# A change to a kernel

A Trainium2 kernel in Tile. Each change is traced through the code before it is run; then its result is given, and at the end why.

## The inputs

From the reference program:

~~~python
D_MODEL = 1024
BATCH = 1
SEQ = 256
DEPTH = 2
GRID_W = 64
MEM_LEN = 256
HEAD_DIM = 64
Q_BLOCK = 128
ROPE_THETA = 10000.0
LN_EPS = 1e-5
RMS_EPS = 1e-6
NA_HEADS = 4
NA_ROWS = 8
NA_COLS = 16
GQA_HEADS = 8
GQA_KV_HEADS = 2
GQA_GROUP = GQA_HEADS // GQA_KV_HEADS
MLA_HEADS = 4
MLA_Q_RANK = 256
MLA_KV_RANK = 128
MLA_NOPE = 64
MLA_ROPE = 32
MLA_V = 64
N_BRANCH = 3
A_WIDTH = NA_HEADS * HEAD_DIM
B_WIDTH = GQA_HEADS * HEAD_DIM
C_WIDTH = MLA_HEADS * MLA_V
IN_SPLITS = (A_WIDTH, A_WIDTH, A_WIDTH,
             B_WIDTH, GQA_KV_HEADS * HEAD_DIM, GQA_KV_HEADS * HEAD_DIM,
             MLA_Q_RANK, MLA_KV_RANK, MLA_ROPE,
             N_BRANCH * D_MODEL)
IN_COLS = sum(IN_SPLITS)
MEM_HEADS = 4
MEM_HEAD_DIM = D_MODEL // MEM_HEADS
D_FF = ((8 * D_MODEL // 3 + 127) // 128) * 128
N_EXPERTS = 8
TOP_K = 2
N_DENSE = (DEPTH + 1) // 2
N_MOE = DEPTH // 2
ALPHA = (2 * DEPTH) ** 0.25
BETA = (8 * DEPTH) ** -0.25
ROT_DIM = HEAD_DIM // 4
ROPE_THETA_2 = 500000.0
def setup_inputs(seed=0):
    out = dict(first_inputs(seed))
    for name, value in second_inputs(seed + 1).items():
        if name != "x":
            out[name + "_2"] = value
    return out
def setup_inputs(seed=0):
    import zlib
    import numpy as np
    out = dict(_drawn_inputs(seed))
    spreads = {}
    factors = {'na_rpb': 2.678,
     'gqa_q_norm': 7.368,
     'gqa_k_norm': 7.962,
     'mla_q_norm': 4.23,
     'mla_kv_norm': 3.431,
     'qk_norm_g_2': 3.703,
     'diff_subln_g_2': 4.268}
    for name, (base, spread) in spreads.items():
        noise = np.random.default_rng([zlib.crc32(name.encode()), seed]).standard_normal(out[name].shape)
        drawn = base * np.exp(spread * noise) if base else spread * noise
        out[name] = jnp.asarray(drawn.astype(out[name].dtype))
    for name, factor in factors.items():
        out[name] = (out[name] * factor).astype(out[name].dtype)
    return out
~~~

## The kernel

This version passes the check below. Parts that the changes do not touch are left out, as marked.

~~~python
import math
from contextlib import ExitStack, nullcontext
import numpy as np
import concourse.bass as bass
import concourse.tile as tile
from concourse import mybir
from concourse.masks import make_identity
from concourse._compat import with_exitstack
F32 = mybir.dt.float32
F32R = mybir.dt.float32r
BF16 = mybir.dt.bfloat16
I32 = mybir.dt.int32
# ... lines 13 to 16 left out
P = 128
D = 1024
S = 256
KC = D // P
DEPTH = 2
DFF = 2816
FC = DFF // P
NEXP = 8
ALPHA = (2 * DEPTH) ** 0.25
LN_EPS = 1e-5
RMS_EPS = 1e-6
NEG = -1.0e30
GONE = -3.0e38
SLOTS = 128
RAW_BUFS = 7
SPLIT_BUFS = 8
TAIL = 8
AHEAD = 4
LEAD = 30
# ... lines 36 to 43 stand in the diff
    out = []
    rest = value
    for _ in range(parts):
        m, e = math.frexp(rest)
        part = math.ldexp(round(math.ldexp(m, bits)), e - bits)
        out.append(part)
        rest -= part
    return out
class _Net:
    def __init__(self, ctx, tc, d, out):
        self.tc, self.nc, self.d, self.out = tc, tc.nc, d, out
        pool = lambda n, b, **k: ctx.enter_context(tc.tile_pool(name=n, bufs=b, **k))
        self.wp = pool("wp", SPLIT_BUFS)
        self.tp = pool("tp", 2)
        self.cp = pool("cp", 1)
        self.gp = pool("gp", 2)
        self.pp = pool("pp", 5)
        self.qp = pool("qp", 3)
        self.sp = pool("sp", 32)
        self.bp = pool("bp", 2)
        self.pmm = pool("pmm", 4, space=PSUM)
# ... lines 65 to 70 stand in the diff
        self.ident = c.tile([P, P], F32, name="ident")
        make_identity(nc, self.ident)
        self.identb = c.tile([P, P], BF16, name="identb")
        nc.vector.tensor_copy(self.identb, self.ident)
    def const(self, name, shape, src):
        t = self.cp.tile([P] + list(shape), F32, name=name)
        self.nc.sync.dma_start(t, src)
        return t
    def load_consts(self):
        d, c, nc = self.d, self.cp, self.nc
        self.rope_b = self.const("rope_b", [2, 128], d["c_rope_b"].rearrange("(t p) c -> p t c", p=P))
        self.rope_c = self.const("rope_c", [2, 64], d["c_rope_c"].rearrange("(t p) c -> p t c", p=P))
        self.namask = self.const("namask", [64], d["c_namask"])
        self.flipm = self.const("flipm", [P], d["c_flip"])
        self.causal = self.const("causal", [P], d["c_causal"])
        self.row = self.const("row", [264], d["c_row"][0].partition_broadcast(P))
# ... lines 87 to 90 left out
    def ptile(self):
        return self.pp.tile([P, 640], F32, tag="p", name="p")
    def qtile(self):
        return self.qp.tile([P, 512], F32, tag="q", name="q")
    def mm(self):
        return self.pmm.tile([P, 512], F32, tag="mm", name="mm")
    def ps_s(self):
        return self.psS.tile([P, 512], F32, tag="S", name="pS")
    def ps_t(self):
        return self.psT.tile([P, 512], F32, tag="T", name="pT")
    def new_x(self):
        return (self.tp.tile([P, KC, S], F32R, tag="Th", name="Th"),
                self.tp.tile([P, KC, S], F32R, tag="Tl", name="Tl"))
    def big(self, dt=F32):
        return (self.cp.tile([P, 6144], dt, tag="G", name="G"), self.cp.tile([P, 5952], dt, tag="Z", name="Z"))
    def copy(self, out, in_):
        self.flip ^= 1
        if self.flip:
            self.nc.scalar.copy(out, in_)
        else:
            self.nc.vector.tensor_copy(out, in_)
    def unit(self, *pieces):
        n = sum(p.shape[2] for p in pieces)
        cuts = [sum(q.shape[2] for q in pieces[:i]) for i in range(len(pieces))]
        return self.split_unit(pieces[0].shape[1], n,
                               [(slice(None), slice(o, o + p.shape[2]), p) for o, p in zip(cuts, pieces)])
    def unit_rows(self, pieces):
        a = sum(p.shape[1] for p in pieces)
        cuts = [sum(q.shape[1] for q in pieces[:i]) for i in range(len(pieces))]
# ... lines 120 to 131 stand in the diff
                nc.vector.tensor_sub(lo, raw, hi.bitcast(F32))
        return hi, lo
    def behind_chain(self):
        if not self.chain:
            return nullcontext()
        self.ahead += 1
        return self.tc.issue_after(self.chain[0 if self.ahead <= AHEAD else -1][1])
    def mm3(self, ps, a, b, first, last):
        mm = self.nc.tensor.matmul
        mm(ps, a[0], b[0], start=first, stop=False)
        mm(ps, a[0], b[1], start=False, stop=False)
        mm(ps, a[1], b[0], start=False, stop=last)
    def proj(self, X, W, pieces, evac, toks=2):
        n = sum(b - a for a, b in pieces)
        per = 2 if n > 256 else 4
        units = [self.unit(*[W[k * P:(k + per) * P, a:b].rearrange("(k p) n -> p k n", p=P) for a, b in pieces])
                 for k in range(0, KC, per)]
        for t in range(toks):
            ps = self.mm()[:, :n]
            for k in range(KC):
                u = units[k // per]
                self.mm3(ps, (X[0][:, k, t * P:(t + 1) * P], X[1][:, k, t * P:(t + 1) * P]),
                         (u[0][:, k % per], u[1][:, k % per]), k == 0, k == KC - 1)
            evac(t, ps)
    def proj_t(self, X, W, c0, evac):
        us = [self.unit(W[k * P:(k + 4) * P, c0:c0 + 256].rearrange("(k p) n -> p k n", p=P)) for k in (0, 4)]
        ps = self.mm().rearrange("p (j s) -> p j s", j=2)
        for j in range(2):
            for k in range(KC):
                u, kk = us[k // 4], k % 4
                self.mm3(ps[:, j], (u[0][:, kk, j * P:(j + 1) * P], u[1][:, kk, j * P:(j + 1) * P]),
                         (X[0][:, k], X[1][:, k]), k == 0, k == KC - 1)
        evac(ps)
    def proj_acc(self, lhs, W, kc, fin):
        tail = min(TAIL, kc)
        self.chain, self.ahead = [], 0
        acc = [[self.ps_s(), self.ps_s()], None]
        acc[1] = [self.mm(), self.mm()]
        def step(u, k, t):
            a = lhs(k, t)
            for half in range(2):
                cs = slice(half * 512, (half + 1) * 512)
                self.mm3(acc[t][half], a, (u[0][:, 0, cs], u[1][:, 0, cs]), k == 0, k == kc - 1)
        def get(k):
            return self.unit(W[k * P:(k + 1) * P].rearrange("(k p) n -> p k n", p=P))
# ... lines 177 to 185 left out
    def split_out(self, ps, hi, lo, scale=None):
        nc = self.nc
        if scale is None:
            a = nc.scalar.copy(hi, ps)
            b = nc.vector.tensor_sub(lo, ps, hi.bitcast(F32))
        else:
            a = nc.scalar.activation(hi, ps, AF.Copy, scale=scale)
            b = nc.vector.scalar_tensor_tensor(lo, ps, scale, hi.bitcast(F32), ALU.mult, ALU.subtract)
        return a.ins, b.ins
    def transpose_split(self, srcs, hi, lo, scale=None):
        ps = self.ps_t()
        n = len(srcs)
        for j, s in enumerate(srcs):
            self.nc.tensor.transpose(ps[:, j * P:(j + 1) * P], s, self.ident)
        return self.split_out(ps[:, :n * P].rearrange("p (n s) -> p n s", n=n), hi, lo, scale)
    def to_x(self, src, t, X, scale=None):
        for g in range(2):
            sl = (slice(None), slice(4 * g, 4 * g + 4), slice(t * P, (t + 1) * P))
            last = self.transpose_split([src[:, (4 * g + j) * P:(4 * g + j + 1) * P] for j in range(4)],
                                        X[0][sl], X[1][sl], scale)
        return last
    def rsqrt(self, v, n):
# ... lines 208 to 210 left out
        nc.vector.tensor_scalar(y.bitcast(I32), y.bitcast(I32), -1, 0x5F3759DF, ALU.mult, ALU.add)
        nc.vector.tensor_scalar(m, v, -0.5, None, ALU.mult)
        for _ in range(3):
            if n == 1:
                nc.vector.scalar_tensor_tensor(t, y, m, y, ALU.mult, ALU.mult)
# ... lines 216 to 218 left out
            nc.vector.scalar_tensor_tensor(y, t, 1.5, y, ALU.add, ALU.mult)
        return y
    def bcast_row(self, src):
        t = self.gp.tile([P, D], F32, tag="gb", name="gb")
        self.nc.sync.dma_start(t, src.partition_broadcast(P))
        return t
    def layer_norm(self, halves, dst, g, b, sums):
        nc = self.nc
        nmu, ss, v = self.small(1), self.small(2), self.small(1)
        nc.vector.tensor_scalar(nmu, sums[:, 0:1], sums[:, 1:2], -1.0 / D, ALU.add, ALU.mult)
        for i in range(2):
            nc.scalar.activation(self.ptile()[:, :512], halves[i], AF.Square, bias=nmu, accum_out=ss[:, i:i + 1])
        for i in range(2):
            s = slice(i * 512, (i + 1) * 512)
            nc.vector.scalar_tensor_tensor(dst[:, s], halves[i], nmu, g[:, s], ALU.add, ALU.mult)
        nc.vector.tensor_scalar(v, ss[:, 0:1], ss[:, 1:2], 1.0 / D, ALU.add, ALU.mult)
        nc.vector.tensor_scalar(v, v, LN_EPS, None, ALU.add)
        r = self.rsqrt(v, 1)
        for i in range(2):
            s = slice(i * 512, (i + 1) * 512)
            nc.vector.scalar_tensor_tensor(dst[:, s], dst[:, s], r, b[:, s], ALU.mult, ALU.add)
    def post_norm(self, g, b, X):
        nc = self.nc
        def fin(t, acc):
            x = self.h[:, t]
            parts, sums = [], self.small(2)
            for i in range(2):
                s = slice(i * 512, (i + 1) * 512)
                parts.append(self.ptile()[:, :512])
                nc.vector.scalar_tensor_tensor(parts[i], x[:, s], ALPHA, acc[i], ALU.mult, ALU.add,
                                               accum_out=sums[:, i:i + 1])
            self.layer_norm(parts, x, g, b, sums)
            self.chain.append(self.to_x(x, t, X))
        return fin
    def rms_to_x(self, t, g, X):
# ... lines 254 to 256 left out
        for i in range(2):
            nc.scalar.activation(self.ptile()[:, :512], x[:, i * 512:(i + 1) * 512], AF.Square,
                                 scale=1.0 / 32.0, accum_out=ss[:, i:i + 1])
        nc.vector.scalar_tensor_tensor(v, ss[:, 0:1], RMS_EPS, ss[:, 1:2], ALU.add, ALU.add)
        r = self.rsqrt(v, 1)
        for i in range(2):
            xn = self.ptile()[:, :512]
            s = slice(i * 512, (i + 1) * 512)
            nc.vector.scalar_tensor_tensor(xn, x[:, s], r, g[:, s], ALU.mult, ALU.mult)
            sl = (slice(None), slice(4 * i, 4 * i + 4), slice(t * P, (t + 1) * P))
# ... lines 267 to 297 left out
    def probs_t(self, prob, causal):
        nc = self.nc
        ps = self.ps_t()
        if causal:
            blocks = [(0, 0), (0, 1), (1, 1)]
            src = [0, P, 2 * P]
        else:
            blocks = [(0, 0), (0, 1), (1, 0), (1, 1)]
            src = [0, 2 * P, P, 3 * P]
# ... lines 307 to 312 left out
    def pv(self, yps, pt, v, causal):
        mm = self.nc.tensor.matmul
# ... lines 315 to 319 left out
    def interleave(self, starts, fillers, first=0):
        fillers = list(fillers)
        for f in fillers[:first]:
            f()
        fillers = fillers[first:]
        done, finish = 0, None
        for i, s in enumerate(starts):
            nxt = s()
            upto = (i + 1) * len(fillers) // len(starts)
            for f in fillers[done:upto]:
                f()
            done = upto
            if finish:
                finish()
            finish = nxt
        finish()
    def attend_pair(self, heads, Y, chunk, causal, bias=None, add=None):
# ... lines 337 to 339 left out
        for j, (q, k, v) in enumerate(heads):
# ... lines 341 to 354 left out
            src = sc[:, :n]
            if add is not None:
                nc.vector.tensor_add(prob, src, add)
                src = prob
# ... lines 359 to 361 left out
        def finish():
            pts = [self.probs_t(prob, causal) for prob in probs]
            yps = self.ps_t()[:, :S]
# ... lines 365 to 368 left out
    def mixer1(self, l, X):
        nc, d = self.nc, self.d
        W = d["w_in"][l]
        G, Z = self.big()
# ... lines 373 to 377 left out
        qC = self.gp.tile([P, 4, S], F32, tag="gb", name="qC")
        kC = self.gp.tile([P, 4, S], F32, tag="gb", name="kC")
        gates = G.rearrange("p (c s) -> p c s", s=S)
        Y = self.new_x()
        gain = self.bp.tile([P, 640], F32, tag="gain", name="gain", bufs=1)
        tab = self.bp.tile([P, 2, 2, 128], F32, tag="tab", name="tab", bufs=1)
# ... lines 384 to 404 left out
        for t in range(2):
# ... lines 406 to 417 left out
            sl = (slice(None), slice(5, 8), slice(t * P, (t + 1) * P))
            self.transpose_split([stg[:, j * P:(j + 1) * P] for j in range(3)], Y[0][sl], Y[1][sl])
        zchunk(512, 1024)
        for i in range(2):
            self.proj_t(X, W, 256 * i,
                        lambda ps, i=i: nc.scalar.activation(qkA[:, 2 * i:2 * i + 2], ps, AF.Copy,
                                                             scale=1.0 if i else 0.125))
# ... lines 425 to 450 left out
        for t in range(2):
# ... lines 452 to 461 left out
            for i, (h0, nh) in enumerate(((0, 8), (8, 2))):
                hs = slice(h0, h0 + nh)
# ... lines 464 to 467 left out
            for kv in range(2):
                hs = slice(4 * kv, 4 * kv + 4)
# ... lines 470 to 498 left out
        def gate(j):
            self.proj_t(X, W, 1952 + 256 * j,
                        lambda ps: nc.scalar.activation(gates[:, 2 * j:2 * j + 2], ps, AF.Tanh, scale=0.5))
        order = [(pair_a, 0), (pair_a, 1), (pair_c, 0), (pair_c, 1)] + [(pair_b, c) for c in range(4)]
        self.interleave([lambda f=f, c=c: f(c) for f, c in order], [lambda j=j: gate(j) for j in range(12)], FIRST_1)
# ... lines 504 to 518 left out
        ps = self.ps_t()
# ... lines 520 to 526 left out
    def na_bias(self, l, h, t):
# ... lines 528 to 530 left out
        base = (l * 4 + h) * 15 * 127
        for r2 in range(2):
            r = 2 * t + r2
            src = bass.AP(rp.tensor, base + (7 - r) * 127, [[1, 64], [127, 4], [1, 64]])
# ... lines 535 to 537 left out
    def merge(self, Y, branches, gates):
# ... lines 539 to 541 left out
        for c in range(4):
            cs = slice(256 * c, 256 * c + 256)
# ... lines 544 to 567 left out
    def mem_prep(self):
        G = self.cp.tile([P, 6144], F32R, tag="G", name="G")
        M = tuple(G[:, o:o + 2048].rearrange("p (k s) -> p k s", k=KC) for o in (0, 2048))
        for t in range(2):
            for g in range(2):
                raw = self.ptile()[:, :512]
                self.nc.sync.dma_start(raw, self.d["mem"][0, t * P:(t + 1) * P, g * 512:(g + 1) * 512])
                sl = (slice(None), slice(4 * g, 4 * g + 4), slice(t * P, (t + 1) * P))
                self.transpose_split([raw[:, j * P:(j + 1) * P] for j in range(4)], M[0][sl], M[1][sl])
        return M
    def mem_kv(self, l, M):
        d = self.d
        Z = self.cp.tile([P, 5952], F32, tag="Z", name="Z")
        self.kM = Z[:, 0:2048].rearrange("p (k s) -> p k s", k=KC)
        self.vM = Z[:, 2048:4096].rearrange("p (t c) -> p t c", t=2)
        W = d["mem_wkv"][l]
        for u in range(4):
            self.proj_t(M, W, 256 * u, lambda ps, u=u: self.copy(self.kM[:, 2 * u:2 * u + 2], ps))
        for u in range(2):
            self.proj(M, W, [(1024 + 512 * u, 1536 + 512 * u)],
                      lambda t, ps, u=u: self.copy(self.vM[:, t, 512 * u:512 * u + 512], ps))
    def mem_attn(self, l, X):
        nc, d = self.nc, self.d
        Y = self.new_x()
        off = [0, S, 2 * S]
        qs = [self.gp.tile([P, 4, S], F32, tag="gb", name="qM") for _ in range(2)]
        for h in range(4):
            dst = qs[h // 2][:, 2 * (h % 2):2 * (h % 2) + 2]
            self.proj_t(X, d["mem_wq"][l], 256 * h,
                        lambda ps, dst=dst: nc.scalar.activation(dst, ps, AF.Copy, scale=1.0 / 16.0))
        for h in range(4):
            qM = qs[h // 2][:, 2 * (h % 2):2 * (h % 2) + 2]
            sc = self.ps_s()
            for t in range(2):
                for c in range(2):
                    nc.tensor.matmul(sc[:, t * S:(t + 1) * S], qM[:, c, t * P:(t + 1) * P],
                                     self.kM[:, 2 * h + c], start=c == 0, stop=c == 1)
            prob = self.ptile()[:, :512]
# ... lines 606 to 608 left out
            yps = self.ps_t().rearrange("p (c s) -> p c s", c=2)
            for c in range(2):
                co = h * 256 + c * P
                self.pv(yps[:, c], pt, lambda kc, co=co: self.vM[:, kc, co:co + P], False)
            self.split_out(yps, Y[0][:, 2 * h:2 * h + 2], Y[1][:, 2 * h:2 * h + 2])
        return Y
    def swiglu_act(self, pa, pg, th, s):
        nc = self.nc
        nc.vector.scalar_tensor_tensor(th, th, 1.0, pa, ALU.add, ALU.mult)
        nc.vector.scalar_tensor_tensor(s, th, 0.5, pg, ALU.mult, ALU.mult)
    def ffn(self, X, wa, wg, wd, fin):
        nc = self.nc
        hi, lo = (a[:, :FC * S].rearrange("p (k s) -> p k s", k=FC) for a in self.big(F32R))
        keep = {}
        def on_a(t, ps):
            th = self.ptile()[:, :512]
            nc.scalar.activation(th, ps.rearrange("p j s -> p (j s)") if t is None else ps, AF.Tanh, scale=0.5)
            keep[t] = (ps, th)
        for c0 in range(0, T_FROM, 512):
            def on_g(t, ps, c0=c0):
                pa, th = keep[t]
                s = self.ptile()[:, :512]
                self.swiglu_act(pa, ps, th, s)
                sl = (slice(None), slice(c0 // P, c0 // P + 4), slice(t * P, (t + 1) * P))
                self.transpose_split([s[:, j * P:(j + 1) * P] for j in range(4)], hi[sl], lo[sl])
            self.proj(X, wa, [(c0, c0 + 512)], on_a)
            self.proj(X, wg, [(c0, c0 + 512)], on_g)
        for c0 in range(T_FROM, DFF, 256):
            def on_g_t(ps, ks=slice(c0 // P, c0 // P + 2)):
                pa, th = keep[None]
                s = self.ptile()[:, :512].rearrange("p (j s) -> p j s", j=2)
                self.swiglu_act(pa, ps, th.rearrange("p (j s) -> p j s", j=2), s)
                self.split_out(s, hi[:, ks], lo[:, ks])
            self.proj_t(X, wa, c0, lambda ps: on_a(None, ps))
            self.proj_t(X, wg, c0, on_g_t)
        self.proj_acc(self.lhs_of((hi, lo)), wd, FC, fin)
    def route(self, X):
        nc, d = self.nc, self.d
        area = self.bp.tile([P, 512], F32, tag="tab", name="routing", bufs=1)
        sel, gate, pos = (area[:, o:o + 16].rearrange("p (t e) -> p t e", t=2) for o in (0, 16, 32))
        rt = area[:, 64:128].rearrange("p (k e) -> p k e", k=KC)
# ... lines 650 to 654 left out
        selb = self.sp.tile([P, 2, NEXP], BF16, tag="rp", name="selb", bufs=4)
        rw = self.sp.tile([P, 2, KC, NEXP], F32R, tag="rp", name="rw", bufs=4)
        nc.scalar.copy(rw[:, 0], rt)
        nc.vector.tensor_sub(rw[:, 1], rt, rw[:, 0].bitcast(F32))
        for t in range(2):
            tok = slice(t * P, (t + 1) * P)
            ps = self.mm()
            for k in range(KC):
                self.mm3(ps[:NEXP, :P], (rw[:, 0, k], rw[:, 1, k]), (X[0][:, k, tok], X[1][:, k, tok]),
                         k == 0, k == KC - 1)
            lt = area[:NEXP, 256 + P * t:256 + P * t + P]
            nc.vector.tensor_copy(lt, ps[:NEXP, :P])
            pt = self.ps_t()
            nc.tensor.transpose(pt[:, :NEXP], lt, self.ident[:NEXP, :NEXP])
            lg, m8, two, work, nm, ex, sm, rc = (self.small(8) for _ in range(8))
            nc.vector.memset(two, -3.2e38)
            nc.vector.tensor_copy(lg, pt[:, :NEXP])
# ... lines 672 to 675 left out
            nc.vector.tensor_scalar(sel[:, t], work, -2.0e38, None, ALU.is_lt)
            nc.vector.tensor_scalar(nm[:, 0:1], m8[:, 0:1], -1.0, None, ALU.mult)
            nc.scalar.activation(ex, lg, AF.Exp, bias=nm[:, 0:1])
            nc.vector.scalar_tensor_tensor(ex, ex, 1.0, sel[:, t], ALU.mult, ALU.mult, accum_out=sm[:, 0:1])
            nc.vector.reciprocal(rc[:, 0:1], sm[:, 0:1])
            nc.vector.tensor_scalar(gate[:, t], ex, rc[:, 0:1], None, ALU.mult)
        ps = self.mm()
        mm = nc.tensor.matmul
        mm(ps[:, 0:8], trib[:, 0], selb[:, 0], start=True, stop=True)
        mm(ps[:, 8:16], trib[:, 0], selb[:, 1], start=True, stop=False)
        mm(ps[:, 8:16], trib[:, 1], selb[:, 0], start=False, stop=True)
        mm(ps[:, 16:24], trib[:, 1], selb[:, 0], start=True, stop=False)
        mm(ps[:, 16:24], trib[:, 1], selb[:, 1], start=False, stop=True)
        nc.vector.tensor_copy(pos, ps[:, 0:16].rearrange("p (t e) -> p t e", t=2))
        most = self.small(1)
        mosti = self.sp.tile([P, 1], I32, tag="mosti", name="mosti", bufs=1)
        nc.vector.tensor_reduce(most, ps[:, 16:24], AX.X, ALU.max)
        nc.vector.tensor_copy(mosti, most)
        return sel, gate, pos, mosti
    def moe(self, X):
        nc = self.nc
        route = self.route(X)
        hs = [a.rearrange("p k s -> p (k s)").rearrange("p (t c) -> p t c", t=2) for a in self.new_x()]
        for t in range(2):
            nc.scalar.copy(hs[0][:, t], self.h[:, t])
# ... lines 701 to 725 stand in the diff
            for j in range(2):
                k = 2 * g + j
                for t in range(2):
                    for part in range(2):
                        mm(ps[:, j], hs[part][:, t, k * P:(k + 1) * P], place[:, t].rearrange("p e s -> p (e s)"),
                           start=t == 0 and part == 0, stop=t == 1 and part == 1)
            self.split_out(ps, xg[0][:, 2 * g:2 * g + 2], xg[1][:, 2 * g:2 * g + 2])
        back = self.qp.tile([P, 2, 2, P], F32R, tag="q", name="back")
        ps = self.ps_t().rearrange("p (e t s) -> p e t s", e=2, t=2)
        for t in range(2):
# ... lines 736 to 744 stand in the diff
        hi, lo = (a[:, o:o + FC * P].rearrange("p (k s) -> p k s", k=FC) for a in mids)
        wgu = d["moe_w_gu"][0, e]
        wd = d["moe_w_down"][0, e]
        for c0, c1 in FF_CHUNKS:
            n = c1 - c0
            keep = []
            def on_a(t, ps):
                th = self.ptile()[:, :n]
                nc.scalar.activation(th, ps, AF.Tanh, scale=0.5)
                keep.append((ps, th))
            def on_g(t, ps):
                pa, th = keep[0]
                s = self.ptile()[:, :n]
                self.swiglu_act(pa, ps, th, s)
                self.transpose_split([s[:, j * P:(j + 1) * P] for j in range(n // P)],
                                     hi[:, c0 // P:c1 // P], lo[:, c0 // P:c1 // P])
            self.proj(X, wgu, [(c0, c1)], on_a, toks=1)
            self.proj(X, wgu, [(DFF + c0, DFF + c1)], on_g, toks=1)
        yps = [self.ps_s(), self.ps_s()]
        for k in range(FC):
            u = self.unit(wd[k * P:(k + 1) * P].rearrange("(k p) n -> p k n", p=P))
# ... lines 766 to 771 stand in the diff
            self.split_out(yps[hf], yh[:, cs], yl[:, cs])
        for t in range(2):
            for hf in range(2):
                cs = slice(hf * 512, (hf + 1) * 512)
                ps = self.ps_t()
                nc.tensor.matmul(ps, back[:, t], yh[:, cs], start=True, stop=False)
# ... lines 778 to 783 stand in the diff
        posf = self.bp.tile([P, 2, 1], F32, tag="posf", name="posf", bufs=1)
        nc.sync.dma_start(posi, d["positions_2"][0].rearrange("(t p) -> p t", p=P))
        nc.vector.tensor_copy(posf.rearrange("p t o -> p (t o)"), posi)
        self.cs2 = self.cp.tile([P, 2, 2, 8], F32, name="cs2")
        r = self.small(16).rearrange("p (t c) -> p t c", t=2)
        k = self.small(16).rearrange("p (t c) -> p t c", t=2)
        nc.vector.tensor_mul(r, posf.to_broadcast([P, 2, 8]), self.row[:, None, 0:8].to_broadcast([P, 2, 8]))
        two_pi = 2.0 * math.pi
        magic = 1.5 * 2.0 ** 23
        for period in (two_pi * 512.0, two_pi):
            nc.vector.tensor_scalar(k, r, 1.0 / period, None, ALU.mult)
            nc.vector.tensor_scalar(k, k, magic, None, ALU.add)
            nc.vector.tensor_scalar(k, k, magic, None, ALU.subtract)
            for part in _split_const(period, TWO_PI_PARTS_BITS, 4):
                nc.vector.scalar_tensor_tensor(r, k, -part, r, ALU.mult, ALU.add)
# ... lines 799 to 801 left out
        nc.vector.scalar_tensor_tensor(k, r, -1.0, r, ALU.mult, ALU.max)
        nc.vector.tensor_scalar(k, k, -1.0, math.pi / 2.0, ALU.mult, ALU.add)
        nc.scalar.activation(self.cs2[:, :, 0], k, AF.Sin)
    def rms_heads(self, x, nh, gains):
        nc = self.nc
        n = nh * 64
        sq = self.ptile()[:, :n]
# ... lines 809 to 811 left out
        nc.vector.tensor_scalar(v, ss, 1.0 / 64.0, RMS_EPS, ALU.mult, ALU.add)
# ... lines 813 to 829 left out
    def heads_t(self, stg, dst, nq):
        nc = self.nc
        ps = self.ps_t()
        for j in range(4):
            nc.tensor.transpose(ps[:, j * P:(j + 1) * P], stg[:, j * P:(j + 1) * P], self.ident)
        v = ps.rearrange("p (j s) -> p j s", j=4)
        if nq:
            nc.scalar.activation(dst[:, :nq], v[:, :nq], AF.Copy, scale=0.125)
        if nq < 4:
            self.copy(dst[:, nq:], v[:, nq:])
    def mixer2(self, l, X):
        nc, d = self.nc, self.d
        W = d["w_in_2"][l]
        G, Z = self.big()
        gates = G.rearrange("p (c s) -> p c s", s=S)
# ... lines 845 to 852 left out
        qC = self.gp.tile([P, 4, S], F32, tag="gb", name="qC")
        kC = self.gp.tile([P, 4, S], F32, tag="gb", name="kC")
        Y = self.new_x()
        lam_init = 0.8 - 0.6 * math.exp(-0.3 * l)
        gain = self.bp.tile([P, 640], F32, tag="gain", name="gain", bufs=1)
# ... lines 858 to 861 left out
        nc.vector.tensor_scalar(sub, sub, 1.0 - lam_init, None, ALU.mult)
        lp = self.bp.tile([P, 256], F32, tag="tab", name="lp", bufs=1)
# ... lines 864 to 871 left out
        wis = [self.sp.tile([P, 8], F32, tag="wi", name="wi", bufs=2) for _ in range(2)]
        def on_a(t, ps):
            stg = self.ptile()
            sv = stg[:, :512].rearrange("p (h c) -> p h c", h=8)
            nc.scalar.copy(stg[:, :320], ps[:, :320])
            nc.scalar.copy(stg[:, 320:384], ps[:, 384:448])
            nc.scalar.copy(vA[:, t], ps[:, 320:384])
            nc.scalar.activation(wis[t], ps[:, 448:456], AF.Copy, scale=512.0 ** -0.5)
# ... lines 880 to 884 left out
        def on_qi(t, ps):
            stg = self.ptile()[:, :512]
            nc.scalar.copy(stg, ps)
            self.rope2(stg.rearrange("p (h c) -> p h c", h=8), 8, t)
            self.heads_t(stg, qI[:, :, t * P:(t + 1) * P], 0)
        def on_qkb(t, ps):
            stg = self.ptile()[:, :512]
            sv = stg.rearrange("p (h c) -> p h c", h=8)
            nc.scalar.copy(stg, ps)
            self.rms_heads(sv, 8, [(0, 4, gq[2]), (4, 4, gq[3])])
            self.rope2(sv, 8, t)
            self.heads_t(stg, qkB[:, :, t * P:(t + 1) * P], 2)
        def on_c(dst, g, nq):
            def f(t, ps):
                stg = self.ptile()[:, :512]
                sv = stg.rearrange("p (h c) -> p h c", h=8)
                nc.scalar.copy(stg, ps)
                self.rms_heads(sv, 8, [(0, 8, g)])
# ... lines 903 to 912 stand in the diff
            acc = isc[:, off[t]:off[t + 1]]
            for h in range(8):
                b = 64 * (h % 2)
                ki = qkA[b:b + 64, 3 - h % 2, :nk]
                sc = self.ps_s()[:, :nk]
                nc.tensor.matmul(sc, qI[b:b + 64, h // 2, t * P:(t + 1) * P], ki, start=True, stop=True)
                rl = self.ptile()[:, :nk]
                nc.scalar.activation(rl, sc, AF.Relu)
                if h == 0:
                    nc.vector.tensor_scalar(acc, rl, wis[t][:, 0:1], None, ALU.mult)
                else:
                    nc.vector.scalar_tensor_tensor(acc, rl, wis[t][:, h:h + 1], acc, ALU.mult, ALU.add)
            dg = isc[:, off[t + 1] - P:off[t + 1]]
            nc.vector.tensor_add(dg, dg, self.causal)
            wk = work[:, off[t]:off[t + 1]]
            for i in range(8):
                m8 = self.small(8)
                src = acc if i == 0 else wk
                nc.vector.max(m8, src)
                nc.vector.match_replace(wk, m8, src, GONE)
# ... lines 933 to 940 stand in the diff
        def pair_b(c):
            heads = []
            for j in range(2):
                b = slice(64 * j, 64 * j + 64)
                vo = 64 * (2 * c + j)
                heads.append((toks(qkB[b, c]), qkB[b, 2 + c], lambda kc, vo=vo: vB[:, kc, vo:vo + 64]))
            return self.attend_pair(heads, Y, 2 + c, True)
        def pair_a(c):
            heads = []
            for j in range(2):
# ... lines 951 to 965 stand in the diff
                              (2, [((w1,), 1, i, 4 + i) for i in range(4)]),
                              (0, [((w0,), 0, i, i) for i in range(2)])], gates)
    def diff_head(self, h, qC, kC, vC, nlam, outs):
        nc = self.nc
        mm = nc.tensor.matmul
        off = [0, P, P + S]
        probs, rcs = [], []
        for c in range(2):
            b = slice(64 * c, 64 * c + 64)
            sc = self.ps_s()
            for t in range(2):
                nk = P * (t + 1)
                mm(sc[:, off[t]:off[t + 1]], qC[b, h, t * P:(t + 1) * P], kC[b, h, :nk], start=True, stop=False)
                mm(sc[:, off[t + 1] - P:off[t + 1]], self.identb, self.causb, start=False, stop=True)
            pr = self.ptile()[:, :384]
            rcs.append(self.softmax_head(sc[:, :384], pr, off, True))
            probs.append(pr)
        nr = self.small(2)
        nc.vector.tensor_scalar(nr, rcs[1], nlam, None, ALU.mult)
        self.divide(probs[0], rcs[0], off)
        for t in range(2):
            s = slice(off[t], off[t + 1])
            nc.vector.scalar_tensor_tensor(probs[0][:, s], probs[1][:, s], nr[:, t:t + 1], probs[0][:, s],
                                           ALU.mult, ALU.add)
        def finish():
            pt = self.probs_t(probs[0], True)
            hs = slice(h * P, (h + 1) * P)
            ps = self.ps_t()
            mm(ps[:, 0:P], pt[:, 0:P], vC[:, 0, hs], start=True, stop=True)
            mm(ps[:, P:2 * P], pt[:, P:2 * P], vC[:, 0, hs], start=True, stop=False)
            mm(ps[:, P:2 * P], pt[:, 2 * P:3 * P], vC[:, 1, hs], start=False, stop=True)
            for t in range(2):
                nc.scalar.copy(outs[t][:, hs], ps[:, t * P:(t + 1) * P])
        return finish
    def diff_out(self, t, outs, sub, Y):
        nc = self.nc
        x = outs[t]
        sq = self.ptile()[:, :512]
# ... lines 1004 to 1006 left out
        nc.vector.tensor_scalar(v, ss, 1.0 / 128.0, RMS_EPS, ALU.mult, ALU.add)
# ... lines 1008 to 1011 left out
        sl = (slice(None), slice(4, 8), slice(t * P, (t + 1) * P))
        self.transpose_split([x[:, j * P:(j + 1) * P] for j in range(4)], Y[0][sl], Y[1][sl])
    def embed(self):
        nc, d = self.nc, self.d
        parts = [[self.ptile()[:, :512] for _ in range(2)] for _ in range(2)]
        g = b = None
        for t in range(2):
            for i in range(2):
                nc.sync.dma_start(parts[t][i], d["x"][0, t * P:(t + 1) * P, i * 512:(i + 1) * 512])
            if t == 0:
                g, b = self.bcast_row(d["emb_ln_g"]), self.bcast_row(d["emb_ln_b"])
        X = self.new_x()
        for t in range(2):
            sums = self.small(2)
            for i in range(2):
                if t == 0:
                    nc.vector.tensor_reduce(sums[:, i:i + 1], parts[t][i], AX.X, ALU.add)
                else:
                    nc.scalar.activation(self.ptile()[:, :512], parts[t][i], AF.Copy, accum_out=sums[:, i:i + 1])
            with self.tc.issue_after(self.chain[0][1]) if t else nullcontext():
                self.layer_norm(parts[t], self.h[:, t], g, b, sums)
                self.chain.append(self.to_x(self.h[:, t], t, X))
# ... lines 1034 to 1036 left out
    def block1_layer(self, l, X):
# ... lines 1038 to 1040 left out
        X = self.new_x()
# ... lines 1042 to 1044 left out
        X = self.new_x()
        self.out_proj(Y, d["mem_wo"][l], self.post_norm(*self.ln_rows(l, 1), X))
        if l == 0:
            Xn = self.new_x()
            self.ffn(X, d["ffn_w_gu"][0][:, :DFF], d["ffn_w_gu"][0][:, DFF:], d["ffn_w_down"][0],
# ... lines 1050 to 1053 left out
        for t in range(2):
            parts, sums = [], self.small(2)
            for i in range(2):
                parts.append(self.ptile()[:, :512])
                nc.vector.tensor_scalar(parts[i], self.h[:, t, i * 512:(i + 1) * 512], 1.0, 0.0, ALU.mult, ALU.add,
                                        accum_out=sums[:, i:i + 1])
            self.layer_norm(parts, self.h[:, t], g, b, sums)
# ... lines 1061 to 1068 left out
        X = self.new_x()
# ... lines 1070 to 1077 left out
        X = self.embed()
        for l in range(DEPTH):
            X = self.block1_layer(l, X)
        X = self.new_x()
# ... lines 1082 to 1089 left out
_INS = ["x", "mem", "emb_ln_g", "emb_ln_b", "w_in", "na_rpb", "gqa_q_norm", "gqa_k_norm", "mla_q_norm",
        "mla_kv_norm", "mla_w_uq", "mla_w_ukv", "w_proj_a", "w_proj_b", "w_proj_c", "w_out", "mem_wq", "mem_wkv",
        "mem_wo", "ln_g", "ln_b", "ffn_w_gu", "ffn_w_down", "moe_router", "moe_w_gu", "moe_w_down", "positions_2",
# ... lines 1093 to 1095 left out
def constants():
    f = np.float32
    t = np.arange(S)
    row, col = (t // 64).astype(f), (t % 64).astype(f)
# ... lines 1100 to 1140 left out
~~~

## The check

Each version is built for the chip and then run in the instruction-level simulator with its race detector on. The run must end, and the outputs must be finite and agree with the reference within bounds. A version can fail by a data race, a semaphore race, a deadlock, NaN or inf, wrong values, a read of memory that it has not written, or a refusal by the build. The simulator fills memory that was never written with NaN and refuses most reads of bytes that still belong to an earlier tile. Tile gives a tile its slot at its first write; tiles of one tag take their slots in the order in which the code first writes them, while other ready work may be reordered; a deadlock over slots is found when the kernel is built.

## Change 1, to the kernel above

~~~diff
--- before.py
+++ after.py
@@ -36,8 +36,16 @@
 LEAD_1 = 30
 LEAD_2 = 30
 T_FROM = 512
+NEXT_SPLIT = 8
+NEXT_RAW = 7
 FIRST_1 = 0
 FIRST_2 = 0
+F1 = 0
+F2 = 0
+F3 = 0
+F4 = 0
+F5 = 0
+F6 = 0
 FF_CHUNKS = [(i, min(i + 512, DFF)) for i in range(0, DFF, 512)]
 TWO_PI_PARTS_BITS = 12
 def _split_const(value, bits, parts):
@@ -65,6 +73,7 @@
         self.psS = pool("psS", 2, space=PSUM)
         self.psT = pool("psT", 2, space=PSUM)
         self.flip = 0
+        self.early = []
         self.chain, self.ahead, self.lead = [], 0, LEAD
         c, nc = self.cp, self.nc
         self.h = c.tile([P, 2, D], F32, name="h")
@@ -120,12 +129,20 @@
         return self.split_unit(a, pieces[0].shape[2],
                                [(slice(o, o + p.shape[1]), slice(None), p) for o, p in zip(cuts, pieces)])
     def split_unit(self, a, n, pieces):
-        nc = self.nc
+        if self.early:
+            shape, raw, parts = self.early.pop(0)
+            assert shape == (a, n)
+            return parts or self.split_raw(a, n, raw)
+        return self.split_raw(a, n, self.load_raw(a, n, pieces))
+    def load_raw(self, a, n, pieces):
         raw = self.wp.tile([P, a, n], F32, tag="raw", name="raw", bufs=RAW_BUFS)
+        for rows, cols, src in pieces:
+            self.nc.sync.dma_start(raw[:, rows, cols], src)
+        return raw
+    def split_raw(self, a, n, raw):
+        nc = self.nc
         hi = self.wp.tile([P, a, n], F32R, tag="hi", name="hi")
         lo = self.wp.tile([P, a, n], F32R, tag="lo", name="lo")
-        for rows, cols, src in pieces:
-            nc.sync.dma_start(raw[:, rows, cols], src)
         with self.tc.high_priority(offset=self.lead) if self.lead else nullcontext():
             nc.scalar.copy(hi, raw)
             with self.behind_chain():
@@ -701,25 +718,37 @@
             nc.vector.tensor_sub(hs[1][:, t], self.h[:, t], hs[0][:, t].bitcast(F32))
             nc.scalar.activation(self.h[:, t], self.h[:, t], AF.Copy, scale=ALPHA)
         state = route[:3] + (hs, self.big(F32R))
+        early = []
+        for i in range(min(NEXT_RAW + NEXT_SPLIT, 16)):
+            c, k = divmod(i, 4)
+            c0 = (c % 2) * DFF + 512 * (c // 2)
+            src = self.d["moe_w_gu"][0, 0][2 * k * P:2 * (k + 1) * P, c0:c0 + 512].rearrange("(k p) n -> p k n", p=P)
+            raw = self.load_raw(2, 512, [(slice(None), slice(None), src)])
+            early.append(((2, 512), raw, self.split_raw(2, 512, raw) if i < NEXT_SPLIT else None))
+        first = self.gather(0, state)
         over = nc.values_load(route[3][0:1, 0:1], min_val=0, max_val=S)
         with self.tc.If(over > SLOTS):
-            self.experts(SLOTS, state)
-        self.experts(0, state)
-    def experts(self, base, state):
+            for e in range(NEXP):
+                self.overflow(e, state)
+        self.early = early
+        self.chain = []
         for e in range(0, NEXP, 2):
-            self.expert_pair(e, base, state)
-    def expert_pair(self, e0, base, state):
-        nc = self.nc
-        self.chain = []
-        sel, gate, pos, hs, mids = state
+            xg, back = self.gather(e, state) if e else first
+            for j in range(2):
+                sl = slice(j * P, (j + 1) * P)
+                self.expert(e + j, j, (xg[0][:, :, sl], xg[1][:, :, sl]), back[:, j], state[1], state[4])
+    def mark(self, dst, t, e, base, state):
+        sel, _, pos = state[:3]
+        self.nc.vector.tensor_scalar(dst, self.row[:, 8 + base:8 + base + P], pos[:, t, e:e + 1], sel[:, t, e:e + 1],
+                                     ALU.is_equal, ALU.mult)
+    def gather(self, e0, state):
+        nc = self.nc
+        hs = state[3]
         mm = nc.tensor.matmul
-        slots = self.row[:, 8 + base:8 + base + P]
         place = self.qp.tile([P, 2, 2, P], F32R, tag="q", name="place")
         for t in range(2):
             for j in range(2):
-                e = e0 + j
-                nc.vector.tensor_scalar(place[:, t, j], slots, pos[:, t, e:e + 1], sel[:, t, e:e + 1],
-                                        ALU.is_equal, ALU.mult)
+                self.mark(place[:, t, j], t, e0 + j, 0, state)
         xg = self.new_x()
         for g in range(4):
             ps = self.ps_t().rearrange("p (k s) -> p k s", k=2)
@@ -736,9 +765,7 @@
             for j in range(2):
                 nc.tensor.transpose(ps[:, j, t], place[:, t, j].bitcast(F32), self.ident)
         nc.scalar.copy(back, ps)
-        for j in range(2):
-            sl = slice(j * P, (j + 1) * P)
-            self.expert(e0 + j, j, (xg[0][:, :, sl], xg[1][:, :, sl]), back[:, j], gate, mids)
+        return xg, back
     def expert(self, e, j, X, back, gate, mids):
         nc, d = self.nc, self.d
         o = j * FC * P
@@ -766,6 +793,9 @@
             for hf in range(2):
                 cs = slice(hf * 512, (hf + 1) * 512)
                 self.mm3(yps[hf], (hi[:, k], lo[:, k]), (u[0][:, 0, cs], u[1][:, 0, cs]), k == 0, k == FC - 1)
+        self.scatter(e, yps, back, gate)
+    def scatter(self, e, yps, back, gate):
+        nc = self.nc
         yh, yl = (self.gp.tile([P, D], F32R, tag="gb", name="y") for _ in range(2))
         for hf in range(2):
             cs = slice(hf * 512, (hf + 1) * 512)
@@ -778,6 +808,56 @@
                 nc.tensor.matmul(ps, back[:, t], yl[:, cs], start=False, stop=True)
                 x = self.h[:, t, cs]
                 nc.vector.scalar_tensor_tensor(x, ps, gate[:, t, e:e + 1], x, ALU.mult, ALU.add)
+    def overflow(self, e, state):
+        nc, d = self.nc, self.d
+        hs, mids = state[3], state[4]
+        mm = nc.tensor.matmul
+        both = self.qp.tile([P, 2, 2, P], F32R, tag="q", name="both")
+        place, back = both[:, 0], both[:, 1]
+        for t in range(2):
+            self.mark(place[:, t], t, e, SLOTS, state)
+        hi, lo = (a[:, :FC * P].rearrange("p (k s) -> p k s", k=FC) for a in mids)
+        xh, xl = (a[:, FC * P:FC * P + D].rearrange("p (k s) -> p k s", k=KC) for a in mids)
+        for g in range(2):
+            ps = self.ps_t().rearrange("p (k s) -> p k s", k=4)
+            for j in range(4):
+                k = 4 * g + j
+                for t in range(2):
+                    for part in range(2):
+                        mm(ps[:, j], hs[part][:, t, k * P:(k + 1) * P], place[:, t],
+                           start=t == 0 and part == 0, stop=t == 1 and part == 1)
+            self.split_out(ps, xh[:, 4 * g:4 * g + 4], xl[:, 4 * g:4 * g + 4])
+        ps = self.ps_t()
+        for t in range(2):
+            nc.tensor.transpose(ps[:, t * P:(t + 1) * P], place[:, t].bitcast(F32), self.ident)
+        nc.scalar.copy(back, ps[:, :S].rearrange("p (t s) -> p t s", t=2))
+        def weights(src):
+            n = src.shape[1]
+            raw = self.ptile()[:, :n]
+            wh, wl = (self.pp.tile([P, 640], F32R, tag="p", name="w")[:, :n] for _ in range(2))
+            nc.sync.dma_start(raw, src)
+            nc.scalar.copy(wh, raw)
+            nc.vector.tensor_sub(wl, raw, wh.bitcast(F32))
+            return wh, wl
+        wgu, wd = d["moe_w_gu"][0, e], d["moe_w_down"][0, e]
+        for c0, c1 in FF_CHUNKS:
+            n = c1 - c0
+            pa, pg = self.mm()[:, :n], self.mm()[:, :n]
+            for ps, o in ((pa, 0), (pg, DFF)):
+                for k in range(KC):
+                    self.mm3(ps, (xh[:, k], xl[:, k]), weights(wgu[k * P:(k + 1) * P, o + c0:o + c1]),
+                             k == 0, k == KC - 1)
+            th, s = (self.gp.tile([P, D], F32, tag="gb", name="act")[:, :n] for _ in range(2))
+            nc.scalar.activation(th, pa, AF.Tanh, scale=0.5)
+            self.swiglu_act(pa, pg, th, s)
+            self.transpose_split([s[:, j * P:(j + 1) * P] for j in range(n // P)],
+                                 hi[:, c0 // P:c1 // P], lo[:, c0 // P:c1 // P])
+        yps = [self.ps_s(), self.ps_s()]
+        for k in range(FC):
+            for hf in range(2):
+                cs = slice(hf * 512, (hf + 1) * 512)
+                self.mm3(yps[hf], (hi[:, k], lo[:, k]), weights(wd[k * P:(k + 1) * P, cs]), k == 0, k == FC - 1)
+        self.scatter(e, yps, back, state[1])
     def rope_tables2(self):
         nc, d = self.nc, self.d
         posi = self.bp.tile([P, 2], I32, tag="posi", name="posi", bufs=1)
@@ -903,10 +983,20 @@
                 self.rope2(sv, 8, t)
                 self.heads_t(stg, dst[:, :, t * P:(t + 1) * P], nq)
             return f
+        def gate(j):
+            self.proj_t(X, W, 3272 + 256 * j,
+                        lambda ps: nc.scalar.activation(gates[:, 2 * j:2 * j + 2], ps, AF.Tanh, scale=0.5))
+        fill = [lambda j=j: gate(j) for j in range(12)]
+        def some(n):
+            for _ in range(n):
+                fill.pop(0)()
         self.lead = LEAD_2
         self.proj(X, W, [(0, 384), (896, 968)], on_a)
+        some(F1)
         self.proj(X, W, [(384, 896)], on_qi)
+        some(F2)
         self.proj(X, W, [(968, 1480)], on_qkb)
+        some(F3)
         off = [0, P, P + S]
         for t in range(2):
             nk = P * (t + 1)
@@ -933,8 +1023,11 @@
             nc.vector.tensor_scalar(acc, wk, -2.0e38, NEG, ALU.is_gt, ALU.mult)
             nc.vector.tensor_add(dg, dg, self.causal)
         self.proj(X, W, [(1480, 1736)], lambda t, ps: self.copy(vB[:, t], ps))
+        some(F4)
         self.proj(X, W, [(1736, 2248)], on_c(qC, gq[4], 4))
+        some(F5)
         self.proj(X, W, [(2248, 2760)], on_c(kC, gq[5], 0))
+        some(F6)
         self.proj(X, W, [(2760, 3272)], lambda t, ps: self.copy(vC[:, t], ps))
         def toks(ap):
             return lambda t: ap[:, t * P:(t + 1) * P]
@@ -951,15 +1044,12 @@
                 b = slice(64 * j, 64 * j + 64)
                 heads.append((toks(qkA[b, c]), qkA[b, 2 + j], lambda kc: vA[:, kc]))
             return self.attend_pair(heads, Y, c, True, add=isc)
-        def gate(j):
-            self.proj_t(X, W, 3272 + 256 * j,
-                        lambda ps: nc.scalar.activation(gates[:, 2 * j:2 * j + 2], ps, AF.Tanh, scale=0.5))
         outs = [Z[:, 1024 + 512 * t:1536 + 512 * t] for t in range(2)]
         order = [(pair_b, 0), (pair_b, 1)]
         order += [(lambda h: self.diff_head(h, qC, kC, vC, nlam, outs), h) for h in range(4)]
         order += [(lambda t: lambda: self.diff_out(t, outs, sub, Y), 0), (lambda t: lambda: self.diff_out(t, outs, sub, Y), 1)]
         order += [(pair_a, 0), (pair_a, 1)]
-        self.interleave([lambda f=f, c=c: f(c) for f, c in order], [lambda j=j: gate(j) for j in range(12)], FIRST_2)
+        self.interleave([lambda f=f, c=c: f(c) for f, c in order], fill, FIRST_2)
         wb = d["w_branch_2"][l]
         w0, w1 = wb[0:512], wb[512:1024]
         return self.merge(Y, [(1, [((w0,), 0, 2 + i, 2 + i) for i in range(2)]),
~~~

### Trace

1. Hunks in order.
- Constants: `NEXT_SPLIT = 8`, `NEXT_RAW = 7`, `F1`..`F6` = 0.
- `__init__`: `self.early = []`.
- `split_unit` becomes `load_raw` (tag raw, 7 slots) plus `split_raw` (tags hi, lo, 8 slots each) and pops `self.early` first.
- `moe`: 15 weight units and `gather(0)` move ahead of the `If`; the `If` body becomes `overflow`; `mark` and `gather` are factored out (tags q, Th, Tl, T).
- `gather` returns `xg, back`.
- `scatter` is cut out of `expert` (tags gb, T).
- New `overflow`: tags q, p, gb, mm, S, T, columns of G and Z.
- Three `mixer2` hunks: `gate` moves up into `fill`, with `some(F1)`..`some(F6)`.

2. `mixer2`. Every `some(0)` loops zero times. `gates` and `W` are defined above the new place of `gate`, and `interleave` receives the same 12 closures through `list(fillers)`. The traced program is the same.

3. `split_unit` with `early` empty. Only the `tile()` calls for hi and lo move behind the DMA; slots are given at first write, so nothing changes.

4. Do the early units match the order in which expert 0 asks for them? `min(7 + 8, 16)` = 15. `proj` with n = 512 has `per = 2`, so four units of shape (2, 512), rows `k*P:(k+2)*P` for k = 0, 2, 4, 6, equal to `2*k*P:2*(k+1)*P` for k = 0..3.
- i = 0: c = 0, `c0` = 0, the a side of chunk (0, 512).
- i = 4: c = 1, `c0` = 2816, the g side.
- i = 8: c = 2, `c0` = 512, the a side of chunk 1.
- i = 14: c = 3, k = 2, `c0` = 3328 = `DFF` + 512, rows 512:768.
The sixteenth request (rows 768:1024) finds the list empty and loads normally. `self.early = early` is set after the `If`, and `gather` calls no `unit`, so the first pop is expert 0's first `proj`. The assert sees (2, 512) on all 15 pops.

5. Do the early tiles fit their slots? Raw 0..6 take the 7 raw slots. Raw 7 needs raw 0 released, which follows its split. Splits 0..7 need 8 hi and 8 lo slots, released by the matmuls of the earlier `mem_wo` projection, which depend on nothing here. After these splits raw 8..14 hold exactly 7 slots. Across the `If`: raw 7 of 7, hi 8 of 8, lo 8 of 8. The question is whether the `If` body asks for any of them. `overflow` takes its weights from `weights`, which uses only tag p; `scatter`, `mark`, `split_out` and `transpose_split` never touch `wp`. Full tags with no request behind them cannot block.

6. After the `If`. The split of raw 8 needs a hi slot, freed when the chunk 0 a-side matmuls have read unit 0. That split frees a raw slot for the sixteenth unit. Each wait points backward in program order, so no cycle forms.

7. `behind_chain` in the early splits. `self.chain` may still hold the `to_x` instructions of the previous `post_norm`; `issue_after` then orders the subtraction behind an earlier instruction that needs no early unit. `self.chain = []` precedes the splits traced after the `If`, so no such edge crosses the block. `proj_acc`'s tail is left out.

8. Th/Tl, 2 slots each. `hs` takes one, and `xg` of `gather(0)` takes the slot of `X` once `route` has read it. Both stay live across the `If`. `overflow` calls no `new_x`; it puts `xh, xl` at columns 2816:3840 of G (6144) and Z (5952), beside `hi, lo` at 0:2816. For e = 2, `xg` waits for expert 1's last read of the first `xg`, an earlier instruction.

9. Tag q, 3 slots. `place` is released after the four transposes; `back` lives across the `If`; `both` makes two. After the block, `gather(2)` holds the old `back`, a new `place` and a new `back`: three at most. The shape [2, 2, 128] of 4-byte elements is 2 KiB, as for `place`.

10. Tag p, 5 slots, inside `overflow`. Call n writes raw, `wh`, `wl`. Call n+1 takes slots four and five for raw and `wh`; its `wl` needs the raw of call n, released after that call's `tensor_sub`. Call n+2 needs `wh`, `wl` of call n, released by its `mm3`. The DMA is F32 to F32, no cast. Tag gb, 2 slots: `th` and `s` per chunk, then `yh`, `yl` after the last `transpose_split`; `expert` already needed both slots, so no gb tile is live from outside.

11. PSUM in `overflow`. The gather bank holds four groups of 128 columns, j = 0..3, each opened by `start=t == 0 and part == 0` and closed before the next opens. The Trainium skill, "PSUM — Partial Sum Buffer", states that a first matmul clears the written-bits of the bank but not its data, so finished groups keep their sums. `split_out` reads all 512 written columns. The transposes write columns 0:256 and the copy reads `ps[:, :S]`. `pa` and `pg` are two of four mm tiles, and `yps` two S tiles, each in its own bank with `k == 0` as start. `swiglu_act` has one PSUM input per instruction. The last chunk has n = 256: `pa`, `th`, `s` are cut to `:n`, and `hi[:, 20:22]` receives two blocks, completing k = 0..21.

12. First writes and values. `place[:, t]` is written by `mark` with `row[:, 136:264]`, inside the 264 columns and equal to the old slice for `base = SLOTS`. `back = both[:, 1]` is written by `nc.scalar.copy` before `scatter` reads `back[:, t]`, a [slot, token] block as in `gather`. `xh`, `xl` are written for k = 0..7 before the chunk loop reads them. State indices: 0..2 are `sel, gate, pos`, 3 is `hs`, 4 is `mids`, as used. `gather(0)` reads `hs`, not `self.h`, so the additions that `overflow` makes to `h` do not reach it. The main experts overwrite G and Z columns 0:5632 before reading them, whether or not the branch ran. Whether `most` exceeds 128 cannot be formed from the inputs; both paths compute the same sums as before.

13. Synchronisation. No explicit semaphore is added or removed. The DMAs of raw 8..14 are issued before the block and read after it through ordinary tile dependencies, as `hs` and the routing area are. SBUF does not grow: every new tile uses an existing tag at or under its size.

14. Weighing. No fault was followed to a failure. The riskiest new access is the set of raw, hi, lo, Th and Tl tiles held full across the `If`, where one request would deadlock at the build. It is closed by `raw = self.ptile()[:, :n]` with the `tag="p"` pair in `weights`, and by `xh, xl` being cut from `mids`. The remaining risk is a slot deadlock from lines left out. The version is forecast to build, run and agree with the reference.

Verdict before the run: it passes the check (chance of passing: 82 in 100).

### Result

The version deadlocked.

~~~text
DeadlockException: Deadlock detected!
Tile gain_36176 (needed by I-36177, InstDMACopy from kernel.py::938) is waiting for a slot of tag 'gain' (without tag= or offset=, a tile's tag is its name) of pool 'bp' (bufs=1); all of that tag's slots are held by gain_29799.
Tile lp_29803 (needed by I-29804, InstDMACopy from kernel.py::944) is waiting for a slot of tag 'tab' of pool 'bp' (bufs=1); all of that tag's slots are held by routing_8794.
Tile hi_20406 (needed by I-20408, InstTensorCopy from kernel.py::147) is waiting for a slot of tag 'hi' (without tag= or offset=, a tile's tag is its name) of pool 'wp' (bufs=8); all of that tag's slots are held by hi_8923, hi_8929, hi_8935, hi_8941, hi_8947, hi_8953, hi_8959, hi_8965.
Tile raw_20461 (needed by I-20462, InstDMACopy from kernel.py::140) is waiting for a slot of tag 'raw' (without tag= or offset=, a tile's tag is its name) of pool 'wp' (bufs=7); all of that tag's slots are held by raw_8969, raw_8971, raw_8973, raw_8975, raw_8977, raw_8979, raw_8981.
Tile both_9056 (needed by I-9055, BassTileConditionalBlock from kernel.py::730) is waiting for a slot of tag 'q' of pool 'qp' (bufs=3); only 1 of that tag's slots is held (by back_9034), but this control-flow block can't start until as many are free as its body uses.
If the tiles on a line above must be live at the same time, raise bufs= for their tag or give some of them another tag.
  line 1227, in kernel: with tile.TileContext(nc) as tc:
~~~

## Trying a fix

The last tile line is the root: the conditional block needs slots of `q` (3) for `both_9056`; only `back_9034` holds one, yet the block cannot start. `moe` calls `overflow` eight times in the `If`, and each call makes `both` with `tag="q"`, so the body rotates through all three slots. `first = self.gather(0, state)` leaves `back` live until the experts after the block: three wanted, two free. Step 9 counted one `both` at a time. The `hi`, `raw`, `tab` and `gain` lines wait behind this. A repair can keep `q` out of the body; a fourth buffer would likely only widen the rotation. G has room: `hi` ends at 2816, `xh` at 3840, and 512 more columns end at 4352 of 6144.

~~~diff
--- before.py
+++ after.py
@@ -813,5 +813,5 @@
         hs, mids = state[3], state[4]
         mm = nc.tensor.matmul
-        both = self.qp.tile([P, 2, 2, P], F32R, tag="q", name="both")
+        both = mids[0][:, FC * P + D:FC * P + D + 4 * P].rearrange("p (b t s) -> p b t s", b=2, t=2)
         place, back = both[:, 0], both[:, 1]
         for t in range(2):
~~~

The body then asks for no `q` slot, so the live `back` cannot stop it. Its other tags, p, gb, mm, S and T, have no visible tile live from outside, and G and Z were already first written there. Columns 3840:4352 are written before being read, and later experts overwrite them. SBUF does not grow. The remaining risk is a second shortage that this message hid, or a hazard of the tiles kept across the block; a pass is the likelier outcome. Chance of passing: 77 in 100.

The patched version passed the check.

The pass confirms that with `both` placed in G the block can start, and no second shortage shows; the patched version was not run on a chip. The patch cures the fault for the check and keeps the early gather. It gives up the rotation of `both` between overflow experts; columns 3840:4352 of Z could hold a second copy. Whether the run took the overflow branch is not shown.

## Why change 1 failed

The rule comes from the message: while a tile of the tag that the body does not use is held, a control-flow block starts only when as many of the tag's slots are free as its whole body allocates. The release of `back` waits for `scatter` of experts 0 and 1, which stands behind the block, so the wait closes on itself. In the passing kernel the body also allocated q tiles, but `expert_pair` wrote and last read each `place` and `back` on one side of the block, so none was held across it. The build stops at the exit of `TileContext`.

On a chip. The build stops while the instructions are being ordered, so no program exists and nothing reaches a chip.

The trace in hindsight. Step 9 went wrong: "`back` lives across the `If`; `both` makes two." It counted tiles live at once, as in straight-line code. The printed code showed the risk: the `both` tile is made inside `overflow`, called in `for e in range(NEXP)` under the `If`. The count needed was the body's allocations against the slots free at entry.

Step 5 applied the right test to raw, hi and lo, and step 8 to Th and Tl: held tags with no request in the body. Tag q was the one held tag that the body does request, yet step 14 left it out of the riskiest accesses and placed the remaining risk in "lines left out", which is false. The patched version brings q under the test of steps 5 and 8: held, but not requested in the body. The counts of steps 4 and 5 hold.

To carry over. When a tile that the body does not use is live across a control-flow block such as `tc.If`, count every allocation of that tag in the whole body, loops unrolled and up to the tag's `bufs`, against the slots free at entry, not only the tiles live at one moment: the block starts only when as many slots are free as its body allocates.
